# A change to a kernel

A Trainium2 kernel in raw Bass. Each change is traced through the code before it is run; then its result is given, and at the end why.

## The inputs

From the reference program:

~~~python
D_MODEL = 1024
BATCH = 1
SEQ = 256
DEPTH = 2
PLE_DIM = 256
N_HEADS = 16
HEAD_DIM = 64
ATT_DIM = N_HEADS * HEAD_DIM
NSA_KV_HEADS = 4
NSA_KV_DIM = NSA_KV_HEADS * HEAD_DIM
CMP_BLOCK = 32
CMP_STRIDE = 16
CMP_HIDDEN = 256
SEL_BLOCK = 64
SEL_TOPN = 16
WINDOW = 512
NSA_Q_BLOCK = 64
NSA_PROJ = ATT_DIM + 6 * NSA_KV_DIM + 3 * N_HEADS
MOBA_KV_HEADS = 4
MOBA_KV_DIM = MOBA_KV_HEADS * HEAD_DIM
MOBA_BLOCK = 256
MOBA_TOPK = 3
MOBA_Q_BLOCK = 16
N_GROUPS = 4
EXPERTS_PER_GROUP = 8
N_EXPERTS = N_GROUPS * EXPERTS_PER_GROUP
TOPK_IN_GROUP = 2
D_EXPERT = 128
NORM_EPS = 1e-6
FORCED_SCORE = 1e9
DEPTH_2 = 4
N_MIXERS = 3
N_SUB = 3
D_FF = 2816
MACARON_W = 0.5
N_A = (DEPTH_2 + 2) // 3
N_B = (DEPTH_2 + 1) // 3
N_C = DEPTH_2 // 3
N_A_VRES = max(N_A - 1, 0)
RW_HEAD = 64
RW_HEADS = D_MODEL // RW_HEAD
RW_DECAY_LORA = max(32, int(round(1.8 * D_MODEL ** 0.5 / 32)) * 32)
RW_AAA_LORA = max(32, int(round(1.8 * D_MODEL ** 0.5 / 32)) * 32)
RW_GN_EPS = 64e-5
MB_GROUPS = 8
def setup_inputs(seed=0):
    out = dict(first_inputs(seed))
    for name, value in second_inputs(seed + 1).items():
        if name != "x":
            out[name + "_2"] = value
    return out
def setup_inputs(seed=0):
    import zlib
    import numpy as np
    out = dict(_drawn_inputs(seed))
    spreads = {}
    factors = {'a_ck_pos': 3.877,
     'k_norm_shared': 2.956,
     'b_q_norm': 2.739,
     'moe_b_expert': 2.916,
     'rw_w1_2': 8.0,
     'rw_w2_2': 8.0,
     'rw_a0_2': 8.0,
     'rw_k_k_2': 4.356,
     'rw_k_a_2': 4.149,
     'rw_ln_w_2': 7.653,
     'rw_ln_b_2': 8.0,
     'rw_v0_2': 8.0,
     'rw_v1_2': 3.424,
     'rw_v2_2': 3.397,
     'mb_conv_b_2': 8.0,
     'mb_D_2': 5.038,
     'mb_norm_g_2': 5.744,
     'sw_q_norm_2': 8.0,
     'sw_k_norm_2': 8.0,
     'sw_sinks_2': 200.0}
    for name, (base, spread) in spreads.items():
        noise = np.random.default_rng([zlib.crc32(name.encode()), seed]).standard_normal(out[name].shape)
        drawn = base * np.exp(spread * noise) if base else spread * noise
        out[name] = jnp.asarray(drawn.astype(out[name].dtype))
    for name, factor in factors.items():
        out[name] = (out[name] * factor).astype(out[name].dtype)
    return out
~~~

## The kernel

This version passes the check below. Parts that the changes do not touch are left out, as marked.

~~~python
from contextlib import ExitStack
import itertools
import numpy as np
import concourse.bass as bass
import concourse.mybir as mybir
from concourse.alu_op_type import AluOpType as ALU
F32 = mybir.dt.float32
FR = mybir.dt.float32r
I32 = mybir.dt.int32
ACT = mybir.ActivationFunctionType
AX = mybir.AxisListType
T = 256
D = 1024
# ... lines 14 to 16 left out
PIECE = 1024
NPIECE = 8
# ... lines 19 to 22 left out
def shape_constants():
# ... lines 24 to 40 left out
    for qb in range(2):
        t = (np.arange(128) + 128 * qb)[:, None, None]
        end = (np.arange(15) * 16 + 31)[None, None, :]
# ... lines 44 to 77 left out
class Layout:
# ... lines 79 to 91 left out
    def fill(self, inputs):
        small = np.zeros((128, self.cols), np.float32)
        for at, rows, cols, fn in self.params:
            a = np.asarray(fn(inputs))
            assert a.shape == (rows, cols), (a.shape, rows, cols)
            small[:rows, at:at + cols] = a
        flat = np.empty((self.size,), np.float32)
        for at, rows, cols, fn in self.chunks:
            a = np.asarray(fn(inputs))
            assert a.shape == (rows, cols), (a.shape, rows, cols)
            flat[at:at + rows * cols] = a.reshape(-1)
        return small, flat
# ... lines 104 to 147 left out
class Signal:
    def __init__(self, sem):
        self.sem, self.count, self.value, self.counted = sem, 0, {}, False
    def up(self, *events, by=1):
        self.count += by
        for event in events:
            self.value[event] = self.count
        return self.sem, by
# ... lines 156 to 158 left out
    def last(self):
        return self.sem, self.count
class Uncounted:
    def then_inc(self, sem, by):
        return self
class Engine:
    def __init__(self, real, identity):
        self.real, self.identity, self.seen = real, identity, {}
    def wait_ge(self, sem, value):
        if self.real is not None and value > self.seen.get(sem.name, 0):
            self.real.wait_ge(sem, value)
            self.seen[sem.name] = value
    def tt(self, out, a, b, op):
        return self.real.tensor_tensor(out, a, b, op) if self.real else Uncounted()
    def ts(self, out, a, s1, s2, op0, op1=None):
        if not self.real:
            return Uncounted()
        if op1 is None:
            return self.real.tensor_scalar(out, a, s1, None, op0)
        return self.real.tensor_scalar(out, a, s1, s2, op0, op1)
    def stt(self, out, a, s, b, op0, op1):
        if not self.real:
            return Uncounted()
        return self.real.scalar_tensor_tensor(out=out, in0=a, scalar=s, in1=b, op0=op0, op1=op1)
# ... lines 183 to 191 left out
    def fill(self, out, value):
        return self.real.memset(out, value) if self.real else Uncounted()
# ... lines 194 to 197 left out
    def act(self, out, a, func, bias=0.0, scale=1.0, accum=None):
        if not self.real:
            return Uncounted()
        return self.real.activation(out, a, func, bias=bias, scale=scale, accum_out=accum)
    def tables(self, name):
        if self.real:
            self.real.preload_act_table_set(name)
    def mm(self, out, l, r, start, stop, skip=False):
        if not self.real:
            return Uncounted()
        return self.real.matmul(out, l, r, start=start, stop=stop, skip_group_check=skip)
# ... lines 209 to 218 left out
        self.at, self.off, self.rows, self.cols, self.dst, self.freed = at, off, rows, cols, dst, []
# ... lines 220 to 222 left out
        self.by, self.old, self.after = by, old, after
# ... lines 224 to 233 left out
        self.st, self.name, self.kt, self.groups = st, name, kt, groups
# ... lines 235 to 239 left out
def build_program(nc, stop=None):
    consts, ccol = shape_constants()
    L = Layout()
# ... lines 243 to 245 left out
    def sb(name, cols, dt=F32, rows=128):
        return ctx.enter_context(nc.sbuf_tensor(name, [rows, cols], dt))
    signals = []
    def signal(name):
        signals.append(Signal(ctx.enter_context(nc.semaphore(name))))
        return signals[-1]
    product, scored, turned, summed, small = (signal(n) for n in ("product", "scored", "turned", "summed", "small"))
    w_hi, x_hi, a_out, a_step = (signal(n) for n in ("w_hi", "x_hi", "a_out", "a_step"))
    w_lo_v, x_lo, v_out, x_new, v_ada, v_step = (
        signal(n) for n in ("w_lo_v", "x_lo", "v_out", "x_new", "v_ada", "v_step"))
    w_lo_g, g_step = signal("w_lo_g"), signal("g_step")
# ... lines 257 to 262 left out
    prm = sb("prm", L.cols)
    cst = sb("cst", NC)
    ones = sb("ones", 256)
    mods = sb("mods", 288)
    cact = sb("cact", 8)
# ... lines 268 to 274 stand in the diff
    dl = sb("dl", 32)
    both_rows, both_cw = sb("both_rows", 32, FR), sb("both_cw", 256, FR)
    WK = 23 * 1024 - 64
    with nc.sbuf_tensor("wk", [128, WK], F32) as region:
        wk = region
    with ExitStack() as other:
        def sc(name, cols, dt):
            return other.enter_context(nc.sbuf_tensor(name, [128, cols], dt))
# ... lines 283 to 287 left out
    with ExitStack() as other:
        other.enter_context(nc.sbuf_tensor("below_hz", [128, 4096], F32))
        hz = other.enter_context(nc.sbuf_tensor("hz", [128, 4096], FR))
# ... lines 291 to 294 left out
    def C(name, rows=128):
        a, n = ccol[name]
        return cst[0:rows, a:a + n]
    def pc(name, i=0, n=1, rows=128):
        return prm[0:rows, pcol[name] + i:pcol[name] + i + n]
    ident = C("ident")
    X3, H3, Q3 = (v3(t, 0, 8, T) for t in (xT, hT, sq))
    Hh, Hl = v3(hx, 0, 8, T), v3(hx, 2048, 8, T)
    Zh, Zl = v3(hz, 0, 8, T), v3(hz, 2048, 8, T)
    Ah, Al = v3(ha, 0, 8, T), v3(ha, 2048, 8, T)
    in_hx = lambda k: (Hh[:, k, :], Hl[:, k, :])
    in_hz = lambda k: (Zh[:, k, :], Zl[:, k, :])
# ... lines 307 to 323 left out
        def take(self, e, key, *freed):
            i = self.ids[self.at % len(self.ids)]
            self.at += 1
            return self.hold(e, i, key, *freed)
# ... lines 328 to 332 left out
    bk = Banks()
    def bank(*key):
        return pb[where.get(key, 0)]
# ... lines 336 to 348 left out
    def piece(raw, c, slot, by, after):
        at = npieces[0]
        npieces[0] += 1
        n = 1
        for d in raw.shape[1:]:
            n *= d
        hi, lo = (wp[:, (2 * slot + j) * PIECE:(2 * slot + j) * PIECE + n] for j in range(2))
        if len(raw.shape) == 3:
            hi, lo = (a.rearrange("p (k n) -> p k n", k=raw.shape[1]) for a in (hi, lo))
        p = Piece(at, raw, hi, lo, c, by, slot_user.get(slot), after)
        slot_user[slot] = p
        c.freed += [({"v": w_lo_v, "g": w_lo_g}[who], ("piece", at)) for who in by]
        return p
    class Weights:
# ... lines 363 to 369 left out
        def one(self, raw, c):
            slot = self.slots[self.n % len(self.slots)]
# ... lines 372 to 403 left out
        def take(self, n):
            early = []
            if len(self.ahead) < n:
                early = self.more(max(n, len(self.slots)) - len(self.ahead))
            out = self.ahead[:n]
            del self.ahead[:n]
            return out, early
        def lin(self, name):
            N, K, _ = self.specs[self.si]
# ... lines 413 to 453 left out
        e.mm(out, w[0], x[0], start, False, skip=True)
        e.mm(out, w[0], x[1], False, False, skip=True)
        return e.mm(out, w[1], x[0], False, stop, skip=True)
    def lin_pe(e, lin, x, ready, freed, behind=lambda m: None):
        for g in lin.groups:
            for n, m in enumerate(g.ms):
                key = (lin.st, lin.name, m)
                ps = bk.take(e, key, (freed, key))
                kk = min(lin.kt, 8)
                for part, p in enumerate(g.pieces):
                    split_ready(e, p)
                    for k in range(kk):
                        c = part * kk + k
                        sig, event = ready(c)
                        e.wait_ge(*sig[event])
                        ins = mm3(e, ps[:, 0:T], [a[:, k, n * 128:(n + 1) * 128] for a in (p.hi, p.lo)], x(c),
                                  c == 0, c == lin.kt - 1)
                    over = [("used", p.at)] if n == len(g.ms) - 1 else []
                    ins.then_inc(*product.up(*over, *([key] if part == len(g.pieces) - 1 else [])))
            for m in g.ms:
                behind(m)
    def squares_dve(e, lin, dst, at=0):
# ... lines 476 to 480 left out
    def squares_act(e, lin, dst, sq3, at=0):
# ... lines 482 to 505 left out
    def gated_dve(e, lin, l):
        for g in lin.groups:
            split_lo_v(e, g.due if g is not lin.groups[-1] else early(lin.st + 1))
            for m in g.ms:
                e.wait_ge(*product[lin.st, lin.name, m])
                e.stt(X3[:, m, :], bank(lin.st, lin.name, m)[:, 0:T], mod(l, 1, 2, m), X3[:, m, :], ALU.mult,
                      ALU.add).then_inc(*x_new.up((lin.st, m), (lin.st, lin.name, m)))
    def newton(e, out, a, b, c, *events):
        e.wait_ge(*v_step.last)
        e.ts(out.bitcast(I32), a.bitcast(I32), -0.5, RSQRT_MAGIC, ALU.mult, ALU.add).then_inc(*v_step.up())
        e.ts(b, a, -0.5, None, ALU.mult).then_inc(*v_step.up())
        for n in range(3):
            e.wait_ge(*v_step.last)
            e.tt(c, out, out, ALU.mult).then_inc(*v_step.up())
            e.wait_ge(*v_step.last)
# ... lines 521 to 526 stand in the diff
            e.wait_ge(*x_new[st - 1, k])
            e.act(Q3[:, k, :], X3[:, k, :], ACT.Square).then_inc(*a_step.up((st, "square", k)))
    def norm_pairs_pool(e, st):
        for k in (1, 3, 5):
            e.wait_ge(*a_step[st, "square", k])
            e.tt(Q3[:, k - 1, :], Q3[:, k - 1, :], Q3[:, k, :], ALU.add).then_inc(*g_step.up((st, "pair", k)))
    def norm_pe(e, st):
        ps = bk.take(e, (st, "mean"), (a_out, (st, "minus half")))
        for k in (0, 2, 4, 6, 7):
            if k < 6:
                e.wait_ge(*g_step[st, "pair", k + 1])
            else:
                e.wait_ge(*a_step[st, "square", k])
# ... lines 540 to 629 left out
        ps = bk.take(e, ("ada", i), (v_ada, ("mods", i)))
# ... lines 631 to 634 left out
    def ada_mods_dve(e, i):
        l, c, _ = ada[i]
# ... lines 637 to 644 left out
        s.st = st
# ... lines 646 to 648 left out
    def plan_glu(st, units, first, unit, slot0, after):
        g = Stage()
        g.st, g.units, g.first, g.pieces, g.split, g.rest, g.ada, g.summed = st, units, first, [], [], [], {}, {}
        slot = itertools.count(slot0)
# ... lines 653 to 659 stand in the diff
            u = len(loaded)
            loaded.append(chunk(128, 3072, lambda I: unit(I, u)))
            g.pieces.append([])
            g.split.append([part_of(u, 0), part_of(u, 1)])
# ... lines 664 to 689 left out
    def glu_pe(e, g, ready, hooks=(), cw=None, middle={}):
        st = g.st
        bk.use([4, 5, 6, 7])
        def products(u):
            key = (st, "glu", u)
            ps = bk.take(e, key, (v_out, key))
            if u == 0:
                pair = g.pieces[u][0:2]
# ... lines 698 to 716 left out
        def spread(u):
# ... lines 718 to 753 left out
        st = g.st
# ... lines 755 to 778 left out
        st = g.st
# ... lines 780 to 785 left out
        def up(u):
            e.wait_ge(*a_out[st, "silu", u])
            e.tt(sg[u % 3], sg[u % 3], bank(st, "glu", u)[:, T:2 * T], ALU.mult).then_inc(*v_out.up((st, "glu", u)))
# ... lines 789 to 820 left out
    def head_sums_pe(e, key, base, sq3, n, count, ready):
        ps = bk.take(e, (key, "sum"), (v_step, (key, "sum")))
        for k in range(count):
            sig, event = ready(k)
            e.wait_ge(*sig[event])
            ins = e.mm(ps[base:base + 16, 0:n], half_select(k), sq3[:, k, :], k == 0, k == count - 1)
        ins.then_inc(*summed.up((key, "sum")))
    def head_var_dve(e, key, base, n, mult, add, op1=ALU.add):
        e.wait_ge(*summed[key, "sum"])
        e.wait_ge(*v_step.last)
        ps = bank(key, "sum")[base:base + 16, 0:n]
        if mult is None:
            e.ts(nv[base:base + 16, 0:n], ps, add, None, op1).then_inc(*v_step.up((key, "sum")))
        else:
            e.ts(nv[base:base + 16, 0:n], ps, mult, add, ALU.mult, op1).then_inc(*v_step.up((key, "sum")))
    def head_spread_pe(e, key, k, rows, base, n, root, freed):
        ps = bk.take(e, (key, "spread", k), freed)
        e.wait_ge(*v_step[root])
        e.mm(ps[:, 0:n], half_spread(k, base), rows, True, True).then_inc(*summed.up((key, "spread", k)))
# ... lines 840 to 844 left out
        def __init__(self, h, q, k, bias, v, sink=None, gate=None, first=True, last=True, extra=(), q_key=None, k_key=None,
                     ready=()):
# ... lines 847 to 916 left out
    def attention_dve(e, st, units, off, bias_ready=None):
# ... lines 918 to 964 left out
    def nsa(st):
        S = stage(st)
# ... lines 967 to 982 left out
        w_out = Weights(st, range(8), (x_lo, (st, "o", 7)),
                        (D, D, lambda I, n0, n1: head_rows_of(np.asarray(I["a_w_out"])[0])[:, n0:n1]), ahead=4)
        l_out = w_out.lin("out")
        qT, kT, vS, vW = v3(wk, 0, 8, T), v3(wk, 2048, 4, T), v3(wk, 3072, 2, T), v3(wk, 3584, 2, T)
        gts = v3(wk, 4096, 2, 48)
        bias = [wk[:, 4192 + h * 384:4192 + (h + 1) * 384] for h in range(16)]
# ... lines 989 to 993 left out
        cs, stats = wk[:, a_off:a_off + 240], wk[:, a_off + 240:a_off + 272]
# ... lines 995 to 1151 left out
        def act(e):
            split_hi(e, w.first)
            norm_act(e, st)
            norm_root_act(e, st)
            scaled_act(e, st, "h", Hh)
            for name in ("ck", "cv"):
                due_hi(e, l_win[name])
            for n in range(2):
                squares_act(e, l_k[n], kT[:, 2 * n:2 * n + 2], ksq[:, 2 * n:2 * n + 2])
            for name in ("ck", "cv"):
                for m in range(2):
                    e.wait_ge(*product[st, name + "1", m])
                    e.act(hid[name][:, m, :], bank(st, name + "1", m)[:, 0:60], ACT.Gelu_apprx_tanh).then_inc(
                        *a_out.up((st, name + "1", m)))
            e.wait_ge(*v_out[st, "kc", 0])
            e.act(csq[:, 0, :], kcT[:, 0, :], ACT.Square).then_inc(*a_step.up((st, "kc", 0)))
            squares_act(e, l_q, qT, Q3)
            tokens_act(e, "gate", gts, 48, ACT.Sigmoid)
            tokens_act(e, "vS", vS, 256, ACT.Copy)
            for qb in range(2):
                if qb == 0:
                    tokens_act(e, "vW", vW, 256, ACT.Copy)
                e.wait_ge(*v_step[st, "cdiff", qb])
                e.act(cs, cs, ACT.Exp).then_inc(*a_step.up((st, "cexp", qb)))
            attention_act(e, st, units, a_off)
            split_hi(e, w_out.first)
            last_hi(e, l_out)
# ... lines 1179 to 1186 left out
        S.pe, S.dve, S.act, S.pool = pe, dve, act, pool
    def grouped(st, slots_in, w_kv, w_q, x_kv, t_kv, x_q, t_q, a_off, w_o, slots_out, early, gains, bias, sinks, bias_ready):
# ... lines 1189 to 1192 left out
        w_out = Weights(st, slots_out, (x_new, (st - 1, 7)), (D, D, lambda I, n0, n1: head_rows_of(w_o(I))[:, n0:n1]),
                        ahead=early, later=(x_lo, (st, "o", 7)))
        l_out = w_out.lin("out")
# ... lines 1196 to 1238 left out
        def act(e):
            squares_act(e, l_k, kT, ksq)
            squares_act(e, l_q, qT, Q3)
            for tb in range(2):
                e.wait_ge(*product[st, "v", tb])
                if tb == 0:
                    e.wait_ge(*summed[(st, "k"), "sum"])
                e.act(vv[:, tb, :], bank(st, "v", tb)[:, 0:256], ACT.Copy).then_inc(*a_out.up((st, "v", tb)))
            split_hi(e, w_out.first)
            attention_act(e, st, units, a_off)
            last_hi(e, l_out)
# ... lines 1250 to 1255 left out
        A.w, A.l_out, A.pe, A.dve, A.act, A.pool = w, l_out, pe, dve, act, pool
        return A
    def moba(st):
        S = stage(st)
        offs = [3072, 3456] + [8192 + h * 384 for h in range(14)]
        bias = [wk[:, o:o + 384] for o in offs]
# ... lines 1262 to 1273 left out
        def act(e):
            norm_act(e, st)
            norm_root_act(e, st)
            scaled_act(e, st, "kv", Hh)
            scaled_act(e, st, "q", Zh)
            A.act(e)
# ... lines 1280 to 1283 left out
        S.pe, S.dve, S.act, S.pool = pe, dve, act, pool
    def swa(st, l):
        S = stage(st)
# ... lines 1287 to 1299 left out
        def act(e):
            norm_act(e, st)
            norm_root_act(e, st)
            adaln_act(e, st, l, 1, Hh)
            A.act(e)
# ... lines 1305 to 1307 left out
        S.pe, S.dve, S.act, S.pool = pe, dve, act, pool
    def moe(st, l, slot0, after):
        S = stage(st)
# ... lines 1311 to 1315 left out
        S.first = G_.split[0]
        o = 0
        def take(n):
            nonlocal o
            o += n
            a = sq[:, o - n:o]
            return a.rearrange("p (b n) -> p b n", b=2)
# ... lines 1323 to 1455 left out
        def act(e):
            e.tables("natural_log_exp_and_others")
            for k in range(KD):
                e.wait_ge(*x_new[st - 1, 7])
                e.act(Hh[:, k, :], X3[:, k, :], ACT.Copy, scale=gain(k)).then_inc(*x_hi.up((st, "h", k)))
            def three_units(silu, high):
                split_hi(e, G_.split[1])
                split_hi(e, G_.split[2])
                norm_root_act(e, st)
                split_hi(e, G_.split[3])
            def choice(silu, high):
                for name, a in (("ge", ge), ("e2", e2)):
                    e.wait_ge(*v_step[st, name])
                    e.act(a, a, ACT.Exp).then_inc(*a_step.up((st, name)))
                split_hi(e, G_.rest)
            def gates(silu, high):
                silu(0)
            def weighed(silu, high):
                e.wait_ge(*v_out[st, "cwT"])
                e.act(both_cw[0:32, :], cwT, ACT.Copy).then_inc(*x_hi.up((st, "cwT")))
                silu(1)
                silu(2)
                for u in range(3):
                    high(u)
                split_hi(e, G_.split[4])
                silu(3)
                high(3)
            glu_act(e, G_, (three_units, choice, gates, weighed), True)
# ... lines 1484 to 1491 left out
        S.pe, S.dve, S.act, S.pool = pe, dve, act, pool
    def ffn(st, l, s, w, slot0, after=None):
        S = stage(st)
# ... lines 1495 to 1499 left out
        S.first = G_.split[0]
# ... lines 1501 to 1513 left out
        def act(e):
            norm_act(e, st)
            norm_root_act(e, st)
            adaln_act(e, st, l, s, Hh)
            glu_act(e, G_)
# ... lines 1519 to 1521 left out
        S.pe, S.dve, S.act, S.pool = pe, dve, act, pool
    def ple(st, l):
        S = stage(st)
# ... lines 1525 to 1528 left out
        S.first = w.first
# ... lines 1530 to 1548 left out
        def act(e):
            norm_act(e, st)
            norm_root_act(e, st)
            scaled_act(e, st, "h", Hh)
            e.act(ph, pT, ACT.Copy).then_inc(*x_hi.up((st, "p")))
            for g in l_gate.groups:
                split_hi(e, g.due)
                for m in g.ms:
                    e.wait_ge(*product[st, "gate", m])
                    e.act(Q3[:, m, :], bank(st, "gate", m)[:, 0:T], ACT.Sigmoid).then_inc(*a_out.up((st, "gate", m)))
            last_hi(e, l_proj)
# ... lines 1560 to 1565 left out
        S.pe, S.dve, S.act, S.pool = pe, dve, act, pool
    def mamba(st, l):
        S = stage(st)
# ... lines 1569 to 1573 left out
        S.first = w.first
        l_conv, l_z = w.lin("conv"), w.lin("z")
        w_out = Weights(st, (4, 5, 6, 7), (x_new, (st - 1, 7)),
                        (D, 2048, lambda I, n0, n1: np.asarray(I["mb_w_out_2"])[0][:, n0:n1]), ahead=2,
                        later=(summed, (st, "squares")))
        l_out = w_out.lin("out")
# ... lines 1580 to 1589 left out
        dst = lambda c: xsT[:, c, :] if c < 16 else (BT if c < 24 else CT)[:, c % 8, :]
# ... lines 1591 to 1780 left out
        def act(e):
# ... lines 1782 to 1790 left out
            for g in l_conv.groups:
                split_hi(e, g.due)
                for c in g.ms:
# ... lines 1794 to 1797 left out
                    e.act(acc[c % 3], xp[c % 3][:, 0:T], ACT.Identity, scale=pc("conv0", c),
                          bias=pc("conv_b", c)).then_inc(*a_step.up((st, "tap", c)))
# ... lines 1800 to 1835 left out
        S.pe, S.dve, S.act, S.pool = pe, dve, act, pool
    def rwkv(st, l, j):
        S = stage(st)
# ... lines 1839 to 1841 left out
        r3, k3, v3_, kk3, a3, lw3, c3 = (v3(wk, offs[n], 8, T) for n in ("r", "k", "v", "kk", "a", "lw", "c"))
# ... lines 1843 to 1845 left out
        dx3, gate3, y3 = c3, H3, r3
        ksq, xg = v3(wk, 19392, 8, T), v3(wk, 21440, 8, T)
        ex3 = [v3(wk, spare + i * 768, 3, T) for i in range(2)]
        kn = bsum[:, :]
# ... lines 1850 to 1853 left out
        S.first = w.first
# ... lines 1855 to 1858 left out
        def second(I):
            out = [I_("rw_w2_2")(I), I_("rw_a2_2")(I)]
            if j:
                v2 = I_("rw_v2_2", 0)(I)
                out.append(np.concatenate([v2, np.zeros_like(v2)], 0))
            return np.concatenate(out, 1)
        def third(I):
            g2 = I_("rw_g2_2")(I)
            return np.concatenate([g2[0:128], np.concatenate([g2[128:160], np.zeros_like(g2[0:96])], 0)], 1)
# ... lines 1868 to 1874 stand in the diff
        second_of = lambda i: c2.dst[:, i * 1024:(i + 1) * 1024]
        sig3, diff3 = v3(wk, 15296, 8, T), v3(wk, 17344, 8, T)
        h_w, h_a, h_v = wk[0:64, base:base + T], rsb[0:64, :], hr[0:32, :]
        h_g = [(128, lo[:, 0, :]), (32, lo[0:32, 1, :])]
        names = ["M16", "M16T", "Mo32", "Mo64", "ArbT", "ArkT", "AakT", "M2", "M2T", "TI", "TT"]
# ... lines 1880 to 1882 left out
        class Memory:
            def __init__(self, at, small_at):
                self.mat = {x: a.rearrange("p (u n) -> p u n", u=4) for x, a in zip(names, at)}
                self.mat["M4"], self.mat["M4T"] = self.mat["M16"], self.mat["M16T"]
                self.B, self.K, self.V, self.W, self.U = (v3(wk, small_at + i * 256, 2, 128) for i in range(5))
                o = small_at + 5 * 256
                self.P, self.Pd = wk[:, o:o + 128], wk[:, o + 128:o + 192]
# ... lines 1890 to 1904 stand in the diff
            norm_pe(e, st)
            lin_pe(e, l_r, in_hx, lambda c: (x_lo, (st, "mix", 0, c)), a_out)
            lin_pe(e, l_k, in_ha, lambda c: (x_lo, (st, "mix", 2, c)), a_out)
            lin_pe(e, l_v, in_hx, lambda c: (x_lo, (st, "mix", 3, c)), a_out)
            head_sums_pe(e, (st, "kn"), 0, ksq, T, 8, lambda k: (a_step, (st, "kk2", k)))
            def lora_in(name, at, rank, src, ready):
                w3 = first_of(at, rank)
                for n, a in enumerate(range(0, rank, 128)):
# ... lines 1913 to 1915 left out
                    for k in range(8):
                        sig, event = ready(k)
# ... lines 1918 to 1939 left out
            def sum_bonus(k):
# ... lines 1941 to 1944 left out
                if k == 7:
                    ins.then_inc(*summed.up((st, "bonus")))
            bk.use([0, 2, 3, 4, 5, 6, 7])
            for m in range(8):
                lora_out("g2", m, [c3_.dst[:, 0:1024], c3_.dst[:, 1024:2048]], c3_, [h for _, h in h_g], (st, "g1", 1))
                head_spread_pe(e, (st, "kn"), m, kn, 0, T, (st, "kn root"), (v_out, (st, "kkn", m)))
                if m > 1:
                    sum_bonus(m - 2)
# ... lines 1953 to 1964 stand in the diff
            return e.stt(dst[:, k, :], dx3[:, k, :], pc(f"mu{j}{m}", k), H3[:, k, :], ALU.mult, ALU.add)
        def split_mix_dve(e, m, lo_):
            for k in range(9):
                if k < 8:
                    mixed(e, m, k, Q3).then_inc(*v_step.up((st, "mix", m, k)))
                if k:
                    e.wait_ge(*x_hi[st, "mix", m, k - 1])
                    e.tt(lo_[:, k - 1, :], Q3[:, k - 1, :], (Ah if m == 2 else Hh)[:, k - 1, :], ALU.subtract).then_inc(
# ... lines 1973 to 1982 left out
        def dve(e):
# ... lines 1984 to 1997 left out
            for g in l_v.groups:
                split_lo_v(e, g.due)
                for m in g.ms:
                    e.wait_ge(*product[st, "v", m])
                    e.wait_ge(*a_out[st, "k", m])
                    e.ts(kk3[:, m, :], k3[:, m, :], pc(f"k_k{j}", m), None, ALU.mult).then_inc(*v_step.up((st, "kk", m)))
                    mixed(e, 1, m, a3).then_inc(*v_step.up((st, "xw", m)))
                    mixed(e, 4, m, lw3).then_inc(*v_step.up((st, "xa", m)))
# ... lines 2006 to 2012 stand in the diff
            if j:
                for m in range(8):
                    e.wait_ge(*a_out[st, "v", m])
                    e.tt(diff3[:, m, :], vfirst[:, m * T:(m + 1) * T], v3_[:, m, :], ALU.subtract).then_inc(*v_step.up())
                    e.wait_ge(*v_step.last)
                    e.wait_ge(*a_out[st, "v2", m])
                    e.tt(diff3[:, m, :], diff3[:, m, :], sig3[:, m, :], ALU.mult).then_inc(*v_step.up((st, "diff", m)))
            for k in range(8):
                e1, e2, e3 = (ex3[k % 2][:, n, :] for n in range(3))
                e.wait_ge(*summed[(st, "kn"), "spread", k])
                e.wait_ge(*v_step[st, "kk", k])
                e.tt(kk3[:, k, :], kk3[:, k, :], bank((st, "kn"), "spread", k)[:, 0:T], ALU.mult).then_inc(
                    *v_out.up((st, "kkn", k)))
                e.wait_ge(*a_out[st, "a2", k])
                e.ts(Q3[:, k, :], a3[:, k, :], -1.0, pc(f"k_a{j}", k), ALU.add, ALU.mult).then_inc(*v_step.up())
                e.wait_ge(*v_step.last)
                e.stt(k3[:, k, :], Q3[:, k, :], 1.0, k3[:, k, :], ALU.add, ALU.mult).then_inc(*v_step.up((st, "kmix", k)))
                e.wait_ge(*v_out[st, "kkn", k])
                e.tt(a3[:, k, :], a3[:, k, :], kk3[:, k, :], ALU.mult).then_inc(*v_step.up((st, "akk", k)))
                e.wait_ge(*v_step[st, "kmix", k])
                e.stt(Q3[:, k, :], r3[:, k, :], pc(f"r_k{j}", k), k3[:, k, :], ALU.mult, ALU.mult).then_inc(
# ... lines 2034 to 2036 left out
                e.copy(dl[:, 4 * k:4 * k + 4], e2.rearrange("p (n c) -> p n c", c=64)[:, :, 63])
                e.wait_ge(*a_step[st, "e1", k])
                e.stt(kk3[:, k, :], kk3[:, k, :], -1.0, e1, ALU.mult, ALU.mult).then_inc(*v_step.up((st, "tile", k)))
# ... lines 2040 to 2059 stand in the diff
            norm_root_act(e, st)
            adaln_act(e, st, l, 1, H3)
            for _ in split_mix_act(e, 0, Hh):
                pass
            for lin, dst, mix in ((l_r, r3, split_mix_act(e, 2, Ah)), (l_k, k3, split_mix_act(e, 3, Hh))):
                for g in lin.groups:
                    split_hi(e, g.due)
                    for m in g.ms:
                        e.wait_ge(*product[st, lin.name, m])
                        e.act(dst[:, m, :], bank(st, lin.name, m)[:, 0:T], ACT.Copy).then_inc(
                            *a_out.up((st, lin.name, m)))
                        next(mix)
                next(mix)
            copied_act(e, l_v, v3_)
# ... lines 2074 to 2079 stand in the diff
            hidden("w1", 0, h_w, 64, ACT.Tanh)
            hidden("a1", 0, h_a, 64, ACT.Copy)
            if j:
                hidden("v1", 0, h_v, 32, ACT.Copy)
            for n, (rows, dst) in enumerate(h_g):
                hidden("g1", n, dst, rows, ACT.Sigmoid)
            for name, dst, bias in (("w2", lw3, f"w0{j}"), ("a2", a3, f"a0{j}")) + ((("v2", sig3, "v01"),) if j else ()):
                for m in range(8):
                    e.wait_ge(*product[st, name, m])
                    e.act(dst[:, m, :], bank(st, name, m)[:, 0:T], ACT.Sigmoid, bias=pc(bias, m)).then_inc(
                        *a_out.up((st, name, m)))
# ... lines 2091 to 2096 stand in the diff
                e1, e2, e3 = (ex3[m % 2][:, n, :] for n in range(3))
                e.wait_ge(*v_step[st, "cum", m])
                if m >= 2:
                    e.wait_ge(*v_step[st, "tile", m - 2])
                    e.wait_ge(*g_step[st, "tile", m - 2])
                e.act(e2, c3[:, m, :], ACT.Exp, scale=-KAPPA).then_inc(*a_step.up((st, "e2", m)))
                e.act(e3, c3[:, m, :], ACT.Exp, scale=KAPPA).then_inc(*a_step.up((st, "e3", m)))
                e.wait_ge(*g_step[st, "cut", m])
# ... lines 2105 to 2115 stand in the diff
            for k in range(8):
                e.wait_ge(*x_hi[st, "h", k])
                e.tt(dx3[:, k, 1:T], H3[:, k, 0:T - 1], H3[:, k, 1:T], ALU.subtract).then_inc(*g_step.up((st, "dx", k)))
# ... lines 2119 to 2121 left out
            if j:
                for m in range(8):
                    e.wait_ge(*v_step[st, "diff", m])
                    e.tt(v3_[:, m, :], v3_[:, m, :], diff3[:, m, :], ALU.add).then_inc(*g_step.up((st, "v", m)))
            for k in range(8):
                e3 = ex3[k % 2][:, 2, :]
                e.wait_ge(*v_step[st, "cum", k])
                e.tt(lw3[:, k, :], c3[:, k, :], lw3[:, k, :], ALU.subtract).then_inc(*g_step.up((st, "cut", k)))
                e.wait_ge(*a_step[st, "e3", k])
                e.wait_ge(*v_step[st, "akk", k])
# ... lines 2132 to 2144 stand in the diff
            fm = lambda x3: (lambda u: x3[64 * uns[u][0]:64 * uns[u][0] + 64, m, uns[u][1] * 128:(uns[u][1] + 1) * 128])
            at_, bt_, kt_, rt_ = fm(kk3), fm(a3), fm(k3), fm(r3)
            def by_head(a, b, name):
                for hp in range(2):
# ... lines 2149 to 2153 left out
                    ins.then_inc(*small.up(key))
# ... lines 2155 to 2233 left out
            py = bk.hold(e, n, (st, m, "y"), (v_out, (st, m, "y")))
# ... lines 2235 to 2238 left out
            for c in range(4):
                hf, c2 = divmod(c, 2)
                rs, cs = slice(64 * c2, 64 * c2 + 64), slice(c * 64, (c + 1) * 64)
                if c:
# ... lines 2243 to 2245 left out
                    e.mm(ps[rs, 0:128], kk3[:, m, cs], mem.P[:, :], True, True).then_inc(*small.up(key))
# ... lines 2247 to 2254 left out
                for hp in range(2):
                    ins = e.mm(ps[rs, hp * 64:(hp + 1) * 64], mat["TT"][:, hp * 2 + hf, rs],
                               mem.W[:, hf, hp * 64:(hp + 1) * 64], True, True)
# ... lines 2258 to 2267 stand in the diff
                    for hp in range(2):
                        hs = slice(64 * hp, 64 * hp + 64)
                        e.mm(ps[hs, 0:64], mem.B[rs, hf, hs], mem.U[rs, hf, hs], True, False, skip=True)
                        ins = e.mm(ps[hs, 0:64], mem.K[rs, hf, hs], mem.V[rs, hf, hs], False, True, skip=True)
                    ins.then_inc(*small.up(key))
# ... lines 2273 to 2276 left out
            e.mm(ps[:, 0:T], C("blk64"), y3[:, m, :], True, True).then_inc(*small.up((st, m, "mean")))
            ps = bk.take(e, (st, m, "b"), (v_out, (st, m, "b")))
            e.wait_ge(*v_out[st, "bonus"])
            e.mm(ps[:, 0:T], half_spread(m), hr[0:16, :], True, True).then_inc(*small.up((st, m, "b")))
        def pair_dve(e, m, n, mem):
            mat = mem.mat
# ... lines 2283 to 2322 left out
            for c in range(4):
                hf, c2 = divmod(c, 2)
                rs = slice(64 * c2, 64 * c2 + 64)
# ... lines 2326 to 2336 left out
                if c < 3:
# ... lines 2338 to 2342 left out
                    for hp in range(2):
                        hs = slice(64 * hp, 64 * hp + 64)
# ... lines 2345 to 2350 left out
                    if c < 2:
                        e.wait_ge(*v_out[key])
                        for hp in range(2):
                            hs = slice(64 * hp, 64 * hp + 64)
# ... lines 2355 to 2365 left out
        def pair_act(e, m, n, mem):
            mat = mem.mat
# ... lines 2368 to 2404 left out
        def pair_pool(e, m, n, mem):
            for _ in range(25):
                yield
            e.wait_ge(*a_step[st, "vb", m])
            e.wait_ge(*a_out[st, "g2", m])
            e.tt(v3_[:, m, :], v3_[:, m, :], gate3[:, m, :], ALU.mult).then_inc(*g_step.up((st, "yb", m)))
            e.wait_ge(*a_step[st, "y2", m])
            e.tt(y3[:, m, :], y3[:, m, :], gate3[:, m, :], ALU.mult).then_inc(*g_step.up((st, "yg", m)))
        S.pe, S.dve, S.act, S.pool = pe, dve, act, pool
    nsa(0)
    moe(1, 0, 0, (x_lo, (0, "o", 7)))
    ple(2, 0)
    moba(3)
    moe(4, 1, 0, (x_lo, (3, "o", 7)))
# ... lines 2419 to 2425 stand in the diff
    ffn(12, 2, 0, 0, 1)
    swa(13, 2)
# ... lines 2428 to 2434 stand in the diff
    d_w = nc.dram_tensor("weights", [L.size], F32, kind="ExternalInput").ap()
    d_o = nc.dram_tensor("xT_out", [128, 2048], F32, kind="ExternalOutput").ap()
    def tensor_program(e):
        e.wait_ge(s_in, 48)
        for s in stages:
            s.pe(e)
    def vector_program(e):
# ... lines 2442 to 2447 stand in the diff
        e.fill(selw[:, :], 0.0).then_inc(*v_step.up())
        e.wait_ge(*v_step.last)
        for k in range(8):
            e.fill(selg[:, k * 9:k * 9 + 1], 1.0).then_inc(*v_step.up())
            e.fill(selw[0:64, k * 16 + 2 * k:k * 16 + 2 * k + 1], 1.0).then_inc(*v_step.up())
            e.fill(selw[64:128, k * 16 + 2 * k + 1:k * 16 + 2 * k + 2], 1.0).then_inc(
# ... lines 2454 to 2456 left out
    def scalar_program(e):
        e.wait_ge(s_in, 48)
        e.act(cact[:, :], pc("c", 0, 8), ACT.Silu).then_inc(*a_step.up("cact"))
# ... lines 2460 to 2486 left out
    bk = Banks()
    with ctx, nc.Block() as block:
        @block.sync
        def _(e):
            sync_program(Engine(e, ident))
        @block.tensor
        def _(e):
            tensor_program(Engine(e, ident))
        @block.vector
        def _(e):
            vector_program(Engine(e, ident))
        @block.scalar
        def _(e):
            scalar_program(Engine(e, ident))
        @block.gpsimd
        def _(e):
# ... lines 2503 to 2505 left out
def kernel(**inputs):
# ... lines 2507 to 2511 left out
    small, flat = L.fill(inputs)
# ... lines 2513 to 2516 left out
~~~

## The check

Each version is built for the chip and then run in the instruction-level simulator with its race detector on. The run must end, and the outputs must be finite and agree with the reference within bounds. A version can fail by a data race, a semaphore race, a deadlock, NaN or inf, wrong values, a read of memory that it has not written, or a refusal by the build. The simulator fills memory that was never written with NaN and refuses most reads of bytes that still belong to an earlier tile. The race detector takes semaphore waits and drains, with what follows from them, as order. Queue order serves between TensorE's matmuls and transposes, except in the row-tile case below; on another engine it does not order a compute instruction's write after an earlier compute instruction's read, whatever the distance. It also counts as data races, when nothing orders them, two engines on one PSUM bank and 32-partition quadrant, reads included; two matmuls from different row tiles of one tiling mode into one bank and quadrant; and two Pool instructions in which different Q7 cores both read or both write the same 16 partitions, the cores being counted from each operand's start partition. A wait on an engine's compute instruction covers its earlier compute instructions. Most reads of SBUF or PSUM bytes last written under another tensor's name are refused, padding included.

## Change 1, to the kernel above

~~~diff
--- before.py
+++ after.py
@@ -268,7 +268,7 @@
     rsb = sb("rsb", 256)
     nv, nm, nt = sb("nv", 256), sb("nm", 256), sb("nt", 256)
     gs = sb("gs", 16)
-    eps = sb("eps", 2)
+    eps = sb("eps", 4)
     ring = sb("ring", NSLOT * SLOT)
     selw, selg = sb("selw", 128), sb("selg", 64)
     hr, bsum = sb("hr", 256, rows=48), sb("bsum", 256, rows=16)
@@ -521,6 +521,19 @@
             e.tt(c, c, b, ALU.mult).then_inc(*v_step.up())
             e.wait_ge(*v_step.last)
             e.stt(out, c, 1.5, out, ALU.add, ALU.mult).then_inc(*v_step.up(*(events if n == 2 else ())))
+    def short_root_act(e, key, out, v, t):
+        e.wait_ge(*v_step[key, "sum"])
+        e.act(t, v, ACT.Ln).then_inc(*a_step.up((key, "log")))
+        e.wait_ge(*a_step[key, "log"])
+        e.act(out, t, ACT.Exp, scale=-0.5).then_inc(*a_step.up((key, "root")))
+    def short_root_dve(e, key, out, v, h, t, event):
+        e.ts(h, v, -0.5, None, ALU.mult).then_inc(*v_step.up())
+        e.wait_ge(*a_step[key, "root"])
+        e.tt(t, out, out, ALU.mult).then_inc(*v_step.up())
+        e.wait_ge(*v_step.last)
+        e.tt(t, t, h, ALU.mult).then_inc(*v_step.up())
+        e.wait_ge(*v_step.last)
+        e.stt(out, t, 1.5, out, ALU.add, ALU.mult).then_inc(*v_step.up(event))
     def norm_act(e, st):
         e.tables("natural_log_exp_and_others")
         for k in range(KD):
@@ -653,7 +666,9 @@
         loaded = []
         def part_of(u, j):
             c = loaded[u]
-            p = piece(c.dst[:, j * PIECE:(j + 1) * PIECE], c, next(slot) % NPIECE, ("v", "vg", "g")[j], after)
+            i = next(slot) % NPIECE
+            p = piece(c.dst[:, j * PIECE:(j + 1) * PIECE], c, i, ("v", "vg", "g")[j],
+                      after.get(i) if isinstance(after, dict) else after)
             g.pieces[u].append(p)
             return p
         def fetch():
@@ -1868,7 +1883,7 @@
         c1 = raw_chunk(128, 8 * (64 + 64 + 160 + (32 if j else 0)), first, (product, (st, "g1", 1)))
         c2 = raw_chunk(64, 3072 if j else 2048, second, (product, (st, "v2" if j else "a2", 7)))
         c3_ = raw_chunk(128, 2048, third, (product, (st, "g2", 7)))
-        w_out = Weights(st, (7, 6, 5, 4, 3), (g_step, (st, "yg", 7)),
+        w_out = Weights(st, (6, 7, 3, 4, 5), (small, (st, 7, "mean")),
                         (D, D, lambda I, n0, n1: np.asarray(I["rw_w_o_2"])[j][:, n0:n1]), ahead=4)
         l_out = w_out.lin("out")
         first_of = lambda at, rank: c1.dst[:, 8 * at:8 * (at + rank)].rearrange("p (k n) -> p k n", k=8)
@@ -1890,15 +1905,18 @@
         mems = [Memory([wk[:, base + i * 512:base + (i + 1) * 512] for i in range(11)], base + 11 * 512),
                 Memory([fl[x][:, i * 512:(i + 1) * 512] for x in ("lw", "c") for i in range(4)] +
                        [sq[:, i * 512:(i + 1) * 512] for i in range(3)], spare)]
-        def interleaved(pair):
-            waiting, starts, slots = list(range(8)), [0, 12], [None, None]
-            while waiting or any(slots):
+        def interleaved(pair, tail):
+            waiting, starts, slots, tails = list(range(8)), [0, 12], [None, None], []
+            while waiting or any(slots) or tails:
                 starts[1] -= 1
                 for n in range(2):
                     if slots[n] is None and waiting and starts[n] <= 0:
-                        slots[n] = pair(waiting.pop(0), n, mems[n])
-                    if slots[n] is not None and next(slots[n], "end") == "end":
+                        m = waiting.pop(0)
+                        slots[n] = m, pair(m, n, mems[n])
+                    if slots[n] is not None and next(slots[n][1], "end") == "end":
+                        tails.append(tail(slots[n][0]))
                         slots[n] = None
+                tails = [t for t in tails if next(t, "end") != "end"]
         four = lambda ps: ps[:, :].rearrange("p (u n) -> p u n", u=4)
         two = lambda ps: ps[:, 0:256].rearrange("p (b n) -> p b n", b=2)
         def pe(e):
@@ -1953,12 +1971,9 @@
             sum_bonus(6)
             sum_bonus(7)
             bk.use(range(2, 8))
-            interleaved(lambda m, n, mem: pair_pe(e, m, n, mem))
+            interleaved(lambda m, n, mem: pair_pe(e, m, n, mem), lambda m: tail_pe(e, m))
             bk.use(range(8))
-            head_sums_pe(e, (st, "y"), 0, kk3, T, 8, lambda k: (a_step, (st, "y2", k)))
-            for k in range(8):
-                head_spread_pe(e, (st, "y"), k, hr[0:16, :], 0, T, (st, "y root"), (v_out, (st, "yn", k)))
-            lin_pe(e, l_out, in_hx, lambda c: (x_lo, (st, "o", c)), x_new)
+            lin_pe(e, l_out, in_hz, lambda c: (x_lo, (st, "o", c)), x_new)
         def mixed(e, m, k, dst):
             e.wait_ge(*v_step[st, "dx0", k])
             e.wait_ge(*g_step[st, "dx", k])
@@ -2006,7 +2021,7 @@
             for k in range(8):
                 mixed(e, 5, k, xg).then_inc(*v_step.up((st, "xg", k)))
             head_var_dve(e, (st, "kn"), 0, T, None, 1e-24, ALU.max)
-            newton(e, kn, nv[0:16, :], nm[0:16, :], nt[0:16, :], (st, "kn root"))
+            short_root_dve(e, (st, "kn"), kn, nv[0:16, :], nm[0:16, :], nt[0:16, :], (st, "kn root"))
             for k in range(8):
                 e.wait_ge(*a_out[st, "w2", k])
                 e.scan(c3[:, k, :], C("reset"), lw3[:, k, :]).then_inc(*v_step.up((st, "cum", k)))
@@ -2040,20 +2055,8 @@
             e.wait_ge(*summed[st, "bonus"])
             e.copy(hr[0:16, :], pb[1][0:16, 0:T]).then_inc(*v_out.up((st, "bonus")))
             e.wait_ge(*g_step[st, "tile", 7])
-            interleaved(lambda m, n, mem: pair_dve(e, m, n, mem))
+            interleaved(lambda m, n, mem: pair_dve(e, m, n, mem), lambda m: tail_dve(e, m))
             split_lo_v(e, w_out.first)
-            head_var_dve(e, (st, "y"), 0, T, 1.0 / 64, 64e-5)
-            newton(e, hr[0:16, :], nv[0:16, :], nm[0:16, :], nt[0:16, :], (st, "y root"))
-            for k in range(9):
-                if k < 8:
-                    e.wait_ge(*summed[(st, "y"), "spread", k])
-                    e.wait_ge(*g_step[st, "yg", k])
-                    e.stt(y3[:, k, :], y3[:, k, :], pc(f"ln_w{j}", k), bank((st, "y"), "spread", k)[:, 0:T], ALU.mult,
-                          ALU.mult).then_inc(*v_out.up((st, "yn", k)))
-                if k:
-                    e.wait_ge(*x_hi[st, "o", k - 1])
-                    e.tt(Hl[:, k - 1, :], y3[:, k - 1, :], Hh[:, k - 1, :], ALU.subtract).then_inc(
-                        *x_lo.up((st, "o", k - 1)))
             gated_dve(e, l_out, l)
         def act(e):
             norm_act(e, st)
@@ -2074,6 +2077,7 @@
             for k in range(8):
                 e.wait_ge(*v_step[st, "kk", k])
                 e.act(ksq[:, k, :], kk3[:, k, :], ACT.Square).then_inc(*a_step.up((st, "kk2", k)))
+            short_root_act(e, (st, "kn"), kn, nv[0:16, :], nt[0:16, :])
             def hidden(name, n, dst, rows, func):
                 e.wait_ge(*product[st, name, n])
                 e.act(dst, bank(st, name, n)[0:rows, 0:T], func).then_inc(*a_out.up((st, name, n)))
@@ -2091,6 +2095,7 @@
             if j == 0:
                 e.wait_ge(*a_out[st, "v", 7])
                 e.act(vfirst[:, :], fl["v"], ACT.Copy)
+            e.tables("natural_log_exp_and_others")
             for m in range(8):
                 e.wait_ge(*product[st, "g2", m])
                 e.act(gate3[:, m, :], bank(st, "g2", m)[:, 0:T], ACT.Copy).then_inc(*a_out.up((st, "g2", m)))
@@ -2105,11 +2110,8 @@
                 e.act(e1, lw3[:, m, :], ACT.Exp, scale=-KAPPA).then_inc(*a_step.up((st, "e1", m)))
             e.wait_ge(*g_step[st, "tile", 7])
             e.wait_ge(*v_step[st, "tile", 7])
-            interleaved(lambda m, n, mem: pair_act(e, m, n, mem))
+            interleaved(lambda m, n, mem: pair_act(e, m, n, mem), lambda m: tail_act(e, m))
             split_hi(e, w_out.first)
-            for k in range(8):
-                e.wait_ge(*g_step[st, "y", k])
-                e.act(Hh[:, k, :], y3[:, k, :], ACT.Copy).then_inc(*x_hi.up((st, "o", k)))
             last_hi(e, l_out)
         def pool(e):
             norm_pairs_pool(e, st)
@@ -2132,13 +2134,63 @@
                 e.tt(a3[:, k, :], a3[:, k, :], e3, ALU.mult)
                 e.wait_ge(*v_step[st, "bonus", k])
                 e.tt(k3[:, k, :], k3[:, k, :], e3, ALU.mult).then_inc(*g_step.up((st, "tile", k)))
-            interleaved(lambda m, n, mem: pair_pool(e, m, n, mem))
+            interleaved(lambda m, n, mem: pair_pool(e, m, n, mem), lambda m: tail_pool(e, m))
             split_lo_g(e, w_out.first)
-            for k in range(8):
-                e.wait_ge(*v_out[st, "yn", k])
-                e.wait_ge(*g_step[st, "yb", k])
-                e.tt(y3[:, k, :], y3[:, k, :], v3_[:, k, :], ALU.add).then_inc(*g_step.up((st, "y", k)))
             last_lo_g(e, l_out)
+        def tail_pe(e, m):
+            yield
+            key = (st, m, "square")
+            ps = bk.take(e, key, (a_out, (st, m, "minus half")))
+            e.wait_ge(*a_step[st, "y2", m])
+            e.mm(ps[:, 0:T], C("blk64"), kk3[:, m, :], True, True).then_inc(*small.up(key))
+            for _ in range(5):
+                yield
+        def tail_act(e, m):
+            yield
+            yield
+            e.wait_ge(*small[st, m, "square"])
+            if m:
+                e.wait_ge(*v_out[st, "yn", m - 1])
+            ps = bank(st, m, "square")[:, 0:T]
+            e.act(rsb[:, :], ps, ACT.Ln, bias=eps[:, 2:3], scale=1.0 / 64).then_inc(*a_step.up((st, m, "log")))
+            e.wait_ge(*a_step[st, m, "log"])
+            e.act(nt[:, :], rsb[:, :], ACT.Exp, scale=-0.5).then_inc(*a_step.up((st, m, "root")))
+            e.act(nm[:, :], ps, ACT.Identity, bias=eps[:, 3:4], scale=-0.5 / 64).then_inc(
+                *a_out.up((st, m, "minus half")))
+            yield
+            yield
+            yield
+            e.wait_ge(*g_step[st, "y", m])
+            e.act(Zh[:, m, :], y3[:, m, :], ACT.Copy).then_inc(*x_hi.up((st, "o", m)))
+            yield
+        def tail_dve(e, m):
+            yield
+            yield
+            yield
+            e.wait_ge(*a_step[st, m, "root"])
+            e.tt(rsb[:, :], nt[:, :], nt[:, :], ALU.mult).then_inc(*v_step.up())
+            e.wait_ge(*v_step.last)
+            e.wait_ge(*a_out[st, m, "minus half"])
+            e.tt(rsb[:, :], rsb[:, :], nm[:, :], ALU.mult).then_inc(*v_step.up())
+            e.wait_ge(*v_step.last)
+            e.stt(rsb[:, :], rsb[:, :], 1.5, nt[:, :], ALU.add, ALU.mult).then_inc(*v_step.up((st, m, "scale")))
+            e.wait_ge(*v_step[st, m, "scale"])
+            e.wait_ge(*g_step[st, "yg", m])
+            e.stt(y3[:, m, :], y3[:, m, :], pc(f"ln_w{j}", m), rsb[:, :], ALU.mult, ALU.mult).then_inc(
+                *v_out.up((st, "yn", m)))
+            yield
+            yield
+            yield
+            e.wait_ge(*x_hi[st, "o", m])
+            e.tt(Zl[:, m, :], y3[:, m, :], Zh[:, m, :], ALU.subtract).then_inc(*x_lo.up((st, "o", m)))
+        def tail_pool(e, m):
+            for _ in range(4):
+                yield
+            e.wait_ge(*v_out[st, "yn", m])
+            e.wait_ge(*g_step[st, "yb", m])
+            e.tt(y3[:, m, :], y3[:, m, :], v3_[:, m, :], ALU.add).then_inc(*g_step.up((st, "y", m)))
+            yield
+            yield
         def pair_pe(e, m, n, mem):
             mat = mem.mat
             of = lambda x: (lambda u: mat[x][:, u, :])
@@ -2258,10 +2310,12 @@
                 ins.then_inc(*small.up(key))
                 yield
                 e.wait_ge(*v_out[st, m, "u", c])
-                for hp in range(2):
-                    hs = slice(64 * hp, 64 * hp + 64)
-                    ins = e.mm(py[hs, cs], mem.U[:, hf, hs], mat["ArbT"][:, hp * 2 + hf, rs], False, c == 3, skip=True)
-                ins.then_inc(*small.up((st, m, "y", c)))
+                if c2:
+                    for hp in range(2):
+                        hs = slice(64 * hp, 64 * hp + 64)
+                        ins = e.mm(py[hs, hf * 128:(hf + 1) * 128], mem.U[:, hf, hs], mat["ArbT"][:, hp * 2 + hf, :], False,
+                                   c == 3, skip=True)
+                    ins.then_inc(*small.up((st, m, "y", c)))
                 if c < 3:
                     key = (st, m, "P", c)
                     ps = bk.take(e, key, (v_out, key))
@@ -2419,7 +2473,7 @@
     ple(5, 1)
     ffn(6, 0, 0, 0, 3)
     rwkv(7, 0, 0)
-    ffn(8, 0, 2, 1, 0, (g_step, (7, "y", 7)))
+    ffn(8, 0, 2, 1, 4, {i: (product, (7, "out", 7)) for i in range(3)})
     ffn(9, 1, 0, 0, 2)
     mamba(10, 1)
     ffn(11, 1, 2, 1, 3, (summed, (10, "squares")))
@@ -2428,7 +2482,7 @@
     ffn(14, 2, 2, 1, 1, (x_lo, (13, "o", 7)))
     ffn(15, 3, 0, 0, 3)
     rwkv(16, 3, 1)
-    ffn(17, 3, 2, 1, 0, (g_step, (16, "y", 7)))
+    ffn(17, 3, 2, 1, 4, {i: (product, (16, "out", 7)) for i in range(3)})
     d_x = nc.dram_tensor("xT_in", [128, 2048], F32, kind="ExternalInput").ap()
     d_p = nc.dram_tensor("params", [128, L.cols], F32, kind="ExternalInput").ap()
     d_c = nc.dram_tensor("consts", [128, NC], F32, kind="ExternalInput").ap()
@@ -2442,6 +2496,8 @@
         e.wait_ge(s_in, 48)
         e.fill(ones[:, :], 1.0).then_inc(*v_step.up())
         e.fill(nv[:, :], 1.0).then_inc(*v_step.up())
+        e.fill(eps[:, 2:3], 64e-5).then_inc(*v_step.up())
+        e.fill(eps[:, 3:4], -32e-5).then_inc(*v_step.up())
         e.fill(eps[:, 0:1], 1e-6).then_inc(*v_step.up())
         e.fill(eps[:, 1:2], -0.5e-6).then_inc(*v_step.up("eps"))
         e.fill(selg[:, :], 0.0).then_inc(*v_step.up())
~~~

### Trace

1. The diff in order.
   - `eps` grows from 2 to 4 columns.
   - `short_root_act` and `short_root_dve` are new; they touch `nv`, `nm`, `nt`, `kn`, `a_step`, `v_step`.
   - `part_of` takes a per-slot `after` dictionary.
   - rwkv `w_out` gets slots (6,7,3,4,5) and waits `(small, (st, 7, "mean"))`.
   - `interleaved` gains tails.
   - PE drops the global y sums and spreads; `lin_pe` reads `in_hz`.
   - DVE replaces `newton` for kn by `short_root_dve` and drops the y tail.
   - ACT gains `short_root_act` and a table preload, and drops the Hh loop.
   - Pool drops its y loop.
   - Four `tail_*` generators use `rsb`, `nt`, `nm`, `Zh`, `Zl`, a rotating PSUM bank.
   - The py product runs only for odd `c2`.
   - ffn(8) and ffn(17) start at slot 4 with a dictionary.
   - Two fills set eps columns 2 and 3.

2. Growth of `eps` is 8 bytes per partition. The fills write `eps[:, 2:3]` and `eps[:, 3:4]` before the instruction that raises `"eps"`, so a wait on that event covers them. The line that makes ACT wait for it is left out. 64e-5 under Ln with scale 1/64 gives ln(mean square + eps), and -32e-5 with -0.5/64 gives minus half of the same sum. The two agree.

3. `part_of`: `i = next(slot) % NPIECE` with slot0 = 4 gives 4,5,6,7,0,1,2,3. `after.get(i)` gives None for 3 to 7 and the product event for 0, 1, 2. Would slots 4 and 5 be overwritten under the out projection? Eight pieces of w_out go to 6,7,3,4,5,6,7,3, and `slot_user.get(slot)` passes the old user of each slot, so reuse is recorded. The code that waits on that user is left out.

4. The py product. Before, c = 0,1,2,3 each wrote 64 columns of `py`. Now c = 1 writes columns 0:128 and c = 3 writes 128:256, with the full `ArbT[:, hp * 2 + hf, :]`. The K=128 rows of `mem.U[:, hf, hs]` are the same as before. At c = 1, both 64-row halves of U have been written, since `v_out[st, m, "u", c]` is waited for each c. Events `(st, m, "y", 0)` and `(…, 2)` no longer exist. A reader of them would stand in left-out lines; no printed line waits on them. `stop` at c == 3 remains.

5. Tail of pair m, per-partition temporaries. ACT writes `rsb` by Ln after `small[st, m, "square"]` and, for m ≥ 1, `v_out[st, "yn", m - 1]`. That DVE stt is the last reader of `rsb`, so m = 1 to 7 are ordered, and `nt` and `nm` with them. DVE overwrites `rsb` after `a_step[st, m, "root"]`, raised by the Exp that read `rsb`. Each DVE step then has a `v_step.last` wait or a wait on `"scale"`. For m = 0 the older `rsb` use is `h_a`, read by the a2 products, which ACT waited for. These close.

6. Tail PSUM: `bk.take` is given `(a_out, (st, m, "minus half"))`; both ACT reads of the bank precede or are that instruction. The matmul reads `kk3[:, m, :]` after `a_step[st, "y2", m]`. This closes.

7. `Zh[:, m, :]` is written by ACT after `g_step[st, "y", m]`; Pool reached that after `yn` and `yb`. DVE writes `Zl` after `x_hi[st, "o", m]`, and PE reads both through `x_lo`. `hz` starts 4096 columns into the region shared with `wk`, so it overlays wk arrays; `offs` is left out, so which slices it covers cannot be settled. Nothing is concluded from it.

8. Cycle of waits in the tails: ACT m needs `yn` m-1 from DVE; DVE m needs `root` m; Pool needs `yn` m; ACT then needs `y` m; DVE then `x_hi` m. Each points to an earlier yield of the same m or to m-1, so no cycle appears in the tails alone. Yield counts of the pair bodies are left out.

9. The kn root, on ACT: `e.wait_ge(*v_step[key, "sum"])` with key `(st, "kn")`. `head_var_dve` raises exactly `(key, "sum")` on v_step. Ln writes `nt`, a wait on `"log"` follows, Exp writes `kn` and raises `"root"`. The clamp at 1e-24 keeps Ln finite. ACT reads `nv` properly ordered.

10. The kn root, on DVE. The caller is:
   `head_var_dve(e, (st, "kn"), 0, T, None, 1e-24, ALU.max)`
   followed by
   `short_root_dve(e, (st, "kn"), kn, nv[0:16, :], nm[0:16, :], nt[0:16, :], (st, "kn root"))`.
   With `mult` None the first ends in `e.ts(nv[base:base + 16, 0:n], ps, add, None, op1).then_inc(*v_step.up((key, "sum")))`, a write of `nv[0:16, 0:256]`. The second opens with `e.ts(h, v, -0.5, None, ALU.mult).then_inc(*v_step.up())`, where v is `nv[0:16, :]`, the same bytes. What orders this read after that write?

11. Search for the order. The wait inside `head_var_dve`, `e.wait_ge(*v_step.last)`, stands before the nv write, so its value is one below the write's increment. `short_root_dve` has no wait before its first line; its first wait, `a_step[key, "root"]`, comes after the read. `Engine.wait_ge` emits only explicit waits, and `Engine.ts` adds none. The removed `newton` began with `e.wait_ge(*v_step.last)`, which was the line that closed this pair. No other DVE instruction lies between. The Trainium skill's VectorE page states that the flush between Vector operations does not make a same-engine read-after-write safe, and that a semaphore removes the stale read. So the write of `nv` and the read of `nv` are unordered, on every schedule, in stage 7 and in stage 16.

12. Rest of `short_root_dve`: `tt(t, out, out)` writes `nt` after `root`, which covers ACT's Exp read of `nt`. `tt(t, t, h)` waits `v_step.last`, which also covers `h`. The final stt waits too. Only the first line is bare.

13. Weighing: the unordered `nv` pair is certain and is met in stage 7, before any pair tail or out projection runs. The `hz` overlay and the hidden y events are only possible troubles and come later. The forecast is that the race detector reports a data race on `nv` between two Vector instructions.

Verdict before the run: it fails with a data race (chance of passing: 5 in 100).

### Result

The version failed with a data race.

~~~text
RaceCondition: Single-core race (core 0)
READ(nv) without proper synchronization with prior op WRITE(nv) which is DVE instruction #1891, but this READ is only synchronized with DVE instructions through #1890.
Prior Instruction I-35323 : DVE TensorScalarPtr wait:S[v_step]>=541 out=[dt.float32@nv_set:[[256, 16], [1, 256]]] in=[dt.float32@pb1_set:[[512, 16], [1, 256]], 0.000000000000000000000001] op0=AluOpType.max reverse0=False op1=AluOpType.bypass reverse1=False apply_transpose=False is_tensor_scalar_addr=False is_scalar_tensor_tensor=False is_tensor_tensor_scan=False negate_second_output=False  update:S[v_step]++1
Current Instruction I-35324 : DVE TensorScalarPtr out=[dt.float32@nm_set:[[256, 16], [1, 256]]] in=[dt.float32@nv_set:[[256, 16], [1, 256]], -0.5] op0=AluOpType.mult reverse0=False op1=AluOpType.bypass reverse1=False apply_transpose=False is_tensor_scalar_addr=False is_scalar_tensor_tensor=False is_tensor_tensor_scan=False negate_second_output=False  update:S[v_step]++1
~~~

## Trying a fix

Step 11 found this fault: the message's WRITE(nv), DVE instruction #1891 with op0 max, is the line in `head_var_dve`, and I-35324, times -0.5 into `nm`, is the bare first line of `short_root_dve`, covered only through #1890. A repair can supply the `v_step` wait that `newton` had.

~~~diff
--- before.py
+++ after.py
@@ -528,4 +528,5 @@
         e.act(out, t, ACT.Exp, scale=-0.5).then_inc(*a_step.up((key, "root")))
     def short_root_dve(e, key, out, v, h, t, event):
+        e.wait_ge(*v_step[key, "sum"])
         e.ts(h, v, -0.5, None, ALU.mult).then_inc(*v_step.up())
         e.wait_ge(*a_step[key, "root"])
~~~

The wait on `v_step[key, "sum"]` counts the increment of the `nv` write, so the read that follows is ordered in stages 7 and 16. The event is raised earlier on the same queue, so no deadlock comes from it and no count moves. The risk is a second fault that the first one hid: the `hz` overlay on `wk`, the left-out readers of the y events, or the slot order of `w_out`. Chance of passing: 77 in 100.

The patched version passed the check.

The run confirms that the added wait closes the race in both stages; the patched version was not run on a chip. The patch cures the fault: the wait names the increment of the write that is read. It gives up no part of the change. Moving the first `e.ts` below the wait on `a_step[key, "root"]` would also order it, since ACT waits for the same event.

## Why change 1 failed

The deciding rule is in the Trainium skill's page on VectorE: the flush between Vector operations does not make a same-engine read-after-write safe, and a tail of a freshly written tile was measured stale on trn2. Before the change, the opening wait of `newton` supplied that order. A chip can be harmed: stale `nv` columns would give a wrong `h` and a wrong correction of `kn`. This exact pair was not run on a chip.

The trace in hindsight. The forecast was right. Steps 10 and 11 decided it, and both hold. Steps 2, 3, 4, 7 and 8 left doubts resting on left-out lines: the wait of ACT for the `eps` fills, the wait on the old slot user, readers of the dropped y events, the `hz` overlay on `wk`, and the yield counts. The patched version differs from the failing one by one wait and keeps all of these, so in the simulator they cause no failure; on a chip they are not run.

To carry over. When a new helper replaces one that opened with a wait on the last Vector increment, check that its first instruction is still ordered after the Vector write it reads, by an explicit drain or by a wait that counts that write directly or through another engine. A wait placed before that write or after the read does not order the two. The same holds for any Vector instruction that reads what an earlier one wrote.
